# A change to a kernel

A Trainium2 kernel in Tile. Each change is traced through the code before it is run; then its result is given, and at the end why.

## The inputs

From the reference program:

~~~python
D_MODEL = 1024
BATCH = 1
SEQ = 512
DEPTH = 2
D_PLE = 256
HEAD_DIM = 64
N_HEADS_SGU = 4
N_HEADS_RET = 6
N_HEADS_FOX = 6
W_SGU = N_HEADS_SGU * HEAD_DIM
W_RET = N_HEADS_RET * HEAD_DIM
W_FOX = N_HEADS_FOX * HEAD_DIM
D_MIX = W_SGU + W_RET + W_FOX
CHUNK = 128
D_FF = 4 * D_MODEL
CONV_WIDTH = 3
ROPE_BASE = 10000.0
RMS_EPS = 1e-6
IN_SPLIT_SIZES = (W_SGU, W_SGU, W_RET, W_RET, W_RET, W_RET, W_FOX, W_FOX, W_FOX, N_HEADS_FOX)
N_IN = sum(IN_SPLIT_SIZES)
IN_SPLIT_POINTS = tuple(int(v) for v in np.cumsum(IN_SPLIT_SIZES)[:-1])
kernel_name = "hymba_style_sgu_retention_fox_block"
_drawn_inputs = setup_inputs
def setup_inputs(seed: int = 0) -> dict:
    key = jax.random.key(seed)
    ks = jax.random.split(key, 24)
    f32 = jnp.float32
    def nrm(k, shape, scale):
        return jax.random.normal(k, shape, f32) * scale
    def gain(k, shape):
        return 1.0 + 0.05 * jax.random.normal(k, shape, f32)
    return {
        "x": nrm(ks[0], (BATCH, SEQ, D_MODEL), 1.0),
        "p": nrm(ks[1], (DEPTH, BATCH, SEQ, D_PLE), 1.0),
        "positions": jnp.broadcast_to(jnp.arange(SEQ, dtype=jnp.int32)[None, :], (BATCH, SEQ)),
        "mix_pre_g": gain(ks[2], (DEPTH, D_MODEL)),
        "w_in": nrm(ks[3], (DEPTH, D_MODEL, N_IN), D_MODEL ** -0.5),
        "sgu_v_g": gain(ks[4], (DEPTH, N_HEADS_SGU, HEAD_DIM)),
        "sgu_w": nrm(ks[5], (DEPTH, N_HEADS_SGU, CHUNK, CHUNK), CHUNK ** -0.5),
        "sgu_b": 1.0 + 0.01 * jax.random.normal(ks[6], (DEPTH, N_HEADS_SGU, CHUNK), f32),
        "fox_b_f": 3.0 + 0.5 * jax.random.normal(ks[7], (DEPTH, N_HEADS_FOX), f32),
        "w_o": nrm(ks[8], (DEPTH, D_MIX, D_MODEL), D_MIX ** -0.5),
        "mix_post_g": gain(ks[9], (DEPTH, D_MODEL)),
        "ffn_pre_g": gain(ks[10], (DEPTH, D_MODEL)),
        "w_gate": nrm(ks[11], (DEPTH, D_MODEL, D_FF), D_MODEL ** -0.5),
        "w_up": nrm(ks[12], (DEPTH, D_MODEL, D_FF), D_MODEL ** -0.5),
        "conv_w": nrm(ks[13], (DEPTH, CONV_WIDTH, D_FF), CONV_WIDTH ** -0.5),
        "conv_b": nrm(ks[14], (DEPTH, D_FF), 0.01),
        "w_down": nrm(ks[15], (DEPTH, D_FF, D_MODEL), D_FF ** -0.5),
        "ffn_post_g": gain(ks[16], (DEPTH, D_MODEL)),
        "ple_pre_g": gain(ks[17], (DEPTH, D_MODEL)),
        "w_ple_gate": nrm(ks[18], (DEPTH, D_MODEL, D_MODEL), D_MODEL ** -0.5),
        "w_ple_proj": nrm(ks[19], (DEPTH, D_PLE, D_MODEL), D_PLE ** -0.5),
        "ple_post_g": gain(ks[20], (DEPTH, D_MODEL)),
    }
def setup_inputs(seed=0):
    import zlib
    import numpy as np
    out = dict(_drawn_inputs(seed))
    spreads = {}
    factors = {'sgu_v_g': 94.059, 'sgu_b': 200.0, 'conv_b': 8.0, 'ple_pre_g': 4.199, 'fox_b_f': 26.28}
    for name, (base, spread) in spreads.items():
        noise = np.random.default_rng([zlib.crc32(name.encode()), seed]).standard_normal(out[name].shape)
        drawn = base * np.exp(spread * noise) if base else spread * noise
        out[name] = __import__('jax').numpy.asarray(drawn.astype(out[name].dtype))
    for name, factor in factors.items():
        out[name] = (out[name] * factor).astype(out[name].dtype)
    return out
~~~

## The kernel

This version passes the check below.

~~~python
from contextlib import ExitStack
import numpy as np
import concourse.bass as bass
import concourse.tile as tile
from concourse import mybir
F32 = mybir.dt.float32
F32R = mybir.dt.float32r
BF16 = mybir.dt.bfloat16
I32 = mybir.dt.int32
AF = mybir.ActivationFunctionType
ALU = mybir.AluOpType
AX = mybir.AxisListType
P = 128
D = 1024
S = 512
NCH = 4
DEPTH = 2
KB = 8
DFF = 4096
NIN = 3206
EPS = 1e-6
C_U, C_V, C_RQ, C_RK, C_RV, C_RG, C_FQ, C_FK, C_FV, C_FF = 0, 256, 512, 896, 1280, 1664, 2048, 2432, 2816, 3200
MAGIC = 0x5F3759DF - (1 << 22) - (1 << 31)
ROUND = 12582912.0
def two_pi_parts():
    import math
    from decimal import Decimal
    left = Decimal("6.28318530717958647692528676655900576839433879875021")
    parts = []
    for k in range(4):
        m, e = math.frexp(float(left))
        q = math.floor(m * 64) / 64 if k < 3 else m
        c = float(np.float32(math.ldexp(q, e)))
        parts.append(c)
        left -= Decimal(c)
    parts.append(float(np.float32(float(left))))
    return parts
def constants():
    idx = np.arange(P, dtype=np.float64)
    lg = np.log(1.0 - 2.0 ** (-5.0 - np.arange(6, dtype=np.float64)))
    diff = idx[None, :] - idx[:, None]
    decay = np.where(diff >= 0, np.exp(lg[:, None, None] * np.maximum(diff, 0.0)), 0.0) / 8.0
    qdec = np.exp(lg[:, None] * (idx + 1.0))
    kdec = np.exp(lg[:, None] * (P - 1.0 - idx)) / 8.0
    cd = np.exp(lg * P)
    hf = np.repeat(np.arange(2), 64)
    c = {}
    c["ident"] = np.eye(P)
    c["decay"] = decay.transpose(1, 0, 2).reshape(P, 6 * P)
    c["qdec"] = np.stack([qdec[2 * p + hf] for p in range(3)], 1).reshape(P, 3 * P)
    c["kdec"] = kdec.T
    c["cd"] = np.stack([cd[2 * p + hf] for p in range(3)], 1)
    c["invf"] = (10000.0 ** (-np.arange(32, dtype=np.float64) / 32))[np.arange(P) % 32][:, None]
    c["cum"] = np.concatenate([(idx[:, None] <= idx[None, :]).astype(np.float64), np.ones((P, 384))], 1)
    c["mask"] = np.where(idx[None, :] <= idx[:, None], 0.0, -1e30)
    return {k: np.ascontiguousarray(v.astype(np.float32)) for k, v in c.items()}
def body(ctx, tc, a, out, dbg=None):
    nc = tc.nc
    V, A, G, T = nc.vector, nc.scalar, nc.gpsimd, nc.tensor
    cp = ctx.enter_context(tc.tile_pool(name="cp", bufs=1))
    wp = ctx.enter_context(tc.tile_pool(name="wp", bufs=1))
    pp = ctx.enter_context(tc.tile_pool(name="pp", bufs=8, space=bass.MemoryType.PSUM))
    def bank(name="ps"):
        return pp.tile([P, 512], F32, tag="ps", name=name)
    def wk(name, shape=(P, 512), dt=F32):
        return wp.tile(list(shape), dt, tag="wk", name=name, bufs=11)
    def small(name, n, dt=F32, bufs=4):
        return wp.tile([P, n], dt, tag=f"{name}_{n}", name=name, bufs=bufs)
    def const(name, q=G):
        ap = a["c_" + name]
        t = cp.tile(list(ap.shape), F32, name="k_" + name)
        q.dma_start(out=t, in_=ap)
        return t
    x = cp.tile([P, NCH, D], F32, name="x")
    xv = a["x"][0].rearrange("(c p) d -> p c d", p=P)
    for c in range(NCH):
        nc.sync.dma_start(out=x[:, c, :], in_=xv[:, c, :])
    def gain(name, l):
        t = wp.tile([P, D], F32, tag="gbc", name=f"{name}{l}", bufs=2)
        G.dma_start(out=t, in_=a[name][l:l + 1, :].to_broadcast([P, D]))
        return t
    g_first = gain("mix_pre_g", 0)
    ident = const("ident")
    invf = const("invf")
    posi = wk("posi", dt=I32)
    G.dma_start(out=posi, in_=a["positions"][0:1, :].to_broadcast([P, S]))
    mask = wk("mask", (P, P))
    G.dma_start(out=mask, in_=a["c_mask"])
    decay = const("decay")
    qdec = const("qdec")
    kdec = const("kdec")
    cd = const("cd")
    cum = const("cum")
    ident_b = cp.tile([P, P], BF16, name="ident_b")
    mask_b = cp.tile([P, P], BF16, name="mask_b")
    V.tensor_copy(ident_b, ident)
    V.tensor_copy(mask_b, mask)
    sinT = cp.tile([P, S], F32, name="sinT")
    cosT = cp.tile([P, S], F32, name="cosT")
    def rotary_tables():
        ang = wk("ang")
        n = wk("angn")
        V.tensor_copy(ang, posi)
        V.tensor_scalar(out=ang, in0=ang, scalar1=invf[:, 0:1], scalar2=None, op0=ALU.mult)
        V.tensor_scalar(out=n, in0=ang, scalar1=float(1.0 / (2.0 * np.pi)), scalar2=ROUND, op0=ALU.mult, op1=ALU.add)
        V.tensor_scalar(out=n, in0=n, scalar1=-ROUND, scalar2=None, op0=ALU.add)
        for part in two_pi_parts():
            V.scalar_tensor_tensor(out=ang, in0=n, scalar=-part, in1=ang, op0=ALU.mult, op1=ALU.add)
        V.tensor_scalar(out=ang, in0=ang, scalar1=3.1415925, scalar2=-3.1415925, op0=ALU.min, op1=ALU.max)
        A.activation(sinT, ang, AF.Sin)
        V.scalar_tensor_tensor(out=n, in0=ang, scalar=-1.0, in1=ang, op0=ALU.mult, op1=ALU.max)
        V.tensor_scalar(out=n, in0=n, scalar1=-1.0, scalar2=float(np.pi / 2), op0=ALU.mult, op1=ALU.add)
        A.activation(cosT, n, AF.Sin)
    def rstd(parts, n, width=1, eng=None):
        e = eng or V
        vh = small("vh", width)
        if len(parts) == 2:
            e.tensor_tensor(out=vh, in0=parts[0], in1=parts[1], op=ALU.add)
            src = vh
        else:
            src = parts[0]
        e.tensor_scalar(out=vh, in0=src, scalar1=0.5 / n, scalar2=0.5 * EPS, op0=ALU.mult, op1=ALU.add)
        y = small("y", width)
        yi = y.bitcast(I32)
        e.tensor_scalar(out=yi, in0=vh.bitcast(I32), scalar1=1, scalar2=None, op0=ALU.logical_shift_right)
        e.tensor_scalar(out=yi, in0=yi, scalar1=-1, scalar2=MAGIC, op0=ALU.mult, op1=ALU.add)
        t = small("t", width)
        for _ in range(3):
            if width == 1:
                e.tensor_scalar(out=t, in0=y, scalar1=y[:, 0:1], scalar2=vh[:, 0:1], op0=ALU.mult, op1=ALU.mult)
                e.tensor_scalar(out=y, in0=t, scalar1=1.5, scalar2=y[:, 0:1], op0=ALU.subtract, op1=ALU.mult)
            else:
                e.tensor_tensor(out=t, in0=y, in1=y, op=ALU.mult)
                e.tensor_tensor(out=t, in0=t, in1=vh, op=ALU.mult)
                e.scalar_tensor_tensor(out=y, in0=t, scalar=1.5, in1=y, op0=ALU.subtract, op1=ALU.mult)
        return y
    def junk():
        return wp.tile([P, D], BF16, tag="junk", name="junk", bufs=1)
    def split(dst_hi, dst_lo, src):
        A.copy(dst_hi, src)
        V.tensor_tensor(out=dst_lo, in0=src, in1=dst_hi.bitcast(F32), op=ALU.subtract)
    def new_hT():
        return wp.tile([P, 2, KB, S], F32R, tag="hT", name="hT")
    def norm_chunk(c, g, hT):
        ss = small("ss", 1)
        A.activation(junk(), x[:, c, :], AF.Square, accum_out=ss)
        r = rstd([ss], D)
        for hf in range(2):
            cs = slice(hf * 512, hf * 512 + 512)
            h = wk("h")
            V.scalar_tensor_tensor(out=h, in0=x[:, c, cs], scalar=r[:, 0:1], in1=g[:, cs], op0=ALU.mult, op1=ALU.mult)
            ps = bank("hps")
            for k in range(4):
                T.transpose(ps[:, k * P:(k + 1) * P], h[:, k * P:(k + 1) * P], ident)
            pv = ps.rearrange("p (k t) -> p k t", k=4)
            ks, ts = slice(hf * 4, hf * 4 + 4), slice(c * P, c * P + P)
            split(hT[:, 0, ks, ts], hT[:, 1, ks, ts], pv)
    def post_chunk(c, halves, g):
        ss, fg = [], []
        for hf, src in enumerate(halves):
            s1 = small("s1", 1)
            A.activation(junk()[:, 0:512], src, AF.Square, accum_out=s1)
            f = wk("fg")
            V.tensor_tensor(out=f, in0=src, in1=g[:, hf * 512:hf * 512 + 512], op=ALU.mult)
            ss.append(s1)
            fg.append(f)
        r = rstd(ss, D)
        for hf in range(2):
            cs = slice(hf * 512, hf * 512 + 512)
            V.scalar_tensor_tensor(out=x[:, c, cs], in0=fg[hf], scalar=r[:, 0:1], in1=x[:, c, cs], op0=ALU.mult, op1=ALU.add)
    def raw_tile():
        return wp.tile([P, 1024], F32, tag="raw", name="raw", bufs=3)
    def whl_tile():
        return wp.tile([P, 2, 512], F32R, tag="whl", name="whl", bufs=8)
    def fm_unit(w, col):
        raw = raw_tile()
        nc.sync.dma_start(out=raw.rearrange("p (k n) -> p k n", k=KB), in_=w[:, col:col + P].rearrange("(k p) n -> p k n", p=P))
        ts = []
        for hf in range(2):
            t = whl_tile()
            split(t[:, 0, :], t[:, 1, :], raw[:, hf * 512:hf * 512 + 512])
            ts.append(t)
        return lambda k, i: ts[k // 4][:, i, (k % 4) * P:(k % 4) * P + P]
    def tm_units(w, row, col, n, nk):
        units = []
        for k in range(0, nk, 2):
            raw = raw_tile()
            rv = raw.rearrange("p (k n) -> p k n", k=2)
            r0 = row + k * P
            nc.sync.dma_start(out=rv[:, :, 0:n], in_=w[r0:r0 + 2 * P, col:col + n].rearrange("(k p) n -> p k n", p=P))
            for j in range(2):
                t = whl_tile()
                split(t[:, 0, 0:n], t[:, 1, 0:n], rv[:, j, 0:n])
                units.append(t)
        return units
    def mm3(ps, l_hi, l_lo, r_hi, r_lo, first, last):
        T.matmul(ps, lhsT=l_hi, rhs=r_hi, start=first, stop=False)
        T.matmul(ps, lhsT=l_hi, rhs=r_lo, start=False, stop=False)
        T.matmul(ps, lhsT=l_lo, rhs=r_hi, start=False, stop=last)
    def tm_mm(ps, act, k, c, u, n, first, last):
        ts = slice(c * P, c * P + P)
        mm3(ps[:, 0:n], act[:, 0, k, ts], act[:, 1, k, ts], u[:, 0, 0:n], u[:, 1, 0:n], first, last)
    def fm_mm(ps, act, w, t0, t1):
        for k in range(KB):
            mm3(ps[:, t0:t1], w(k, 0), w(k, 1), act[:, 0, k, t0:t1], act[:, 1, k, t0:t1], k == 0, k == KB - 1)
    def tm_chunk_major(act, units, n, done):
        nk = len(units)
        for c in range(NCH):
            ps = bank()
            for k in range(nk):
                tm_mm(ps, act, k, c, units[k], n, k == 0, k == nk - 1)
            done(c, ps)
    def to_concat(cc, blk, o):
        ps = bank("cps")
        for c in range(NCH):
            T.transpose(ps[:, c * P:(c + 1) * P], o[:, c * P:(c + 1) * P], ident)
        split(cc[:, 0, blk, :], cc[:, 1, blk, :], ps)
    def mixers(l, hT):
        w_in = a["w_in"][l]
        big = wp.tile([P, 4096], F32, tag="big", name="mixb")
        a16 = wp.tile([P, 4096], F32, tag="a16", name="mixa")
        rv = big[:, 0:1536].rearrange("p (c n) -> p c n", c=NCH)
        sg = big[:, 1536:3072].rearrange("p (c n) -> p c n", c=NCH)
        au = big[:, 3072:4096].rearrange("p (c n) -> p c n", c=NCH)
        fv = a16[:, 0:1536].rearrange("p (c n) -> p c n", c=NCH)
        av = a16[:, 1536:2560].rearrange("p (c n) -> p c n", c=NCH)
        cst = a16[0:6, 2560:4096].rearrange("p (r t) -> p r t", r=3)
        cc = wp.tile([P, 2, KB, S], F32R, tag="act", name="cc")
        wn = wk("sguw")
        G.dma_start(out=wn.rearrange("p (h s) -> p h s", h=4), in_=a["sgu_w"][l].rearrange("h t s -> t h s"))
        G.affine_select(out=wn, in_=wn, pattern=[[0, 4], [-1, P]], compare_op=ALU.is_ge, fill=0.0, base=0, channel_multiplier=1)
        ps = bank("wtps")
        for h in range(4):
            T.transpose(ps[:, h * P:(h + 1) * P], wn[:, h * P:(h + 1) * P], ident)
        wT = wp.tile([P, 512], F32, tag="wT", name="wT")
        A.copy(wT, ps)
        sb = wk("sgub", (P, P))
        G.dma_start(out=sb[0:4, :], in_=a["sgu_b"][l])
        ps = bank("sbps")
        T.transpose(ps[:, 0:4], sb[0:4, :], ident[0:4, 0:4])
        bT = small("bT", 4, bufs=2)
        V.tensor_copy(bT, ps[:, 0:4])
        gv = wp.tile([P, 256], F32, tag="gv", name="gv")
        G.dma_start(out=gv, in_=a["sgu_v_g"][l].rearrange("h d -> (h d)").unsqueeze(0).to_broadcast([P, 256]))
        fb = small("fb", 6, bufs=2)
        G.dma_start(out=fb, in_=a["fox_b_f"][l:l + 1, :].to_broadcast([P, 6]))
        def uv_done(c, ps):
            A.activation(au[:, c, :], ps[:, 0:256], AF.Gelu_apprx_tanh)
            A.activation(av[:, c, :], ps[:, 256:512], AF.Gelu_apprx_tanh)
        tm_chunk_major(hT, tm_units(w_in, 0, C_U, 512, KB), 512, uv_done)
        tm_chunk_major(hT, tm_units(w_in, 0, C_RV, 384, KB), 384, lambda c, ps: V.tensor_copy(rv[:, c, :], ps[:, 0:384]))
        ss = small("ss16", 16, bufs=2)
        for hf in range(2):
            sq = wk("sq")
            src = a16[:, 1536 + hf * 512:1536 + hf * 512 + 512]
            A.activation(sq, src, AF.Square)
            V.tensor_reduce(out=ss[:, hf * 8:hf * 8 + 8], in_=sq.rearrange("p (g d) -> p g d", d=64), axis=AX.X, op=ALU.add)
        r16 = rstd([ss], 64, 16)
        for c in range(NCH):
            v3 = av[:, c, :].rearrange("p (h d) -> p h d", h=4)
            V.tensor_tensor(out=v3, in0=v3, in1=r16[:, c * 4:c * 4 + 4].unsqueeze(2).to_broadcast([P, 4, 64]), op=ALU.mult)
            V.tensor_tensor(out=av[:, c, :], in0=av[:, c, :], in1=gv, op=ALU.mult)
        oa = [wk("oa") for _ in range(2)]
        for c2 in range(2):
            ps = bank("sps")
            pv = ps.rearrange("p (c h d) -> p c h d", c=2, h=4)
            for c in range(2):
                for h in range(4):
                    T.matmul(pv[:, c, h, :], lhsT=wT[:, h * P:(h + 1) * P], rhs=av[:, c2 * 2 + c, h * 64:h * 64 + 64], start=True, stop=True)
            for h in range(4):
                ov = oa[h // 2].rearrange("p (c s d) -> p c s d", c=NCH, s=2)
                V.scalar_tensor_tensor(
                    out=ov[:, c2 * 2:c2 * 2 + 2, h % 2, :], in0=pv[:, :, h, :], scalar=bT[:, h:h + 1],
                    in1=au[:, c2 * 2:c2 * 2 + 2, h * 64:h * 64 + 64], op0=ALU.add, op1=ALU.mult)
        for b in range(2):
            to_concat(cc, b, oa[b])
        tm_chunk_major(hT, tm_units(w_in, 0, C_RG, 384, KB), 384, lambda c, ps: A.activation(sg[:, c, :], ps[:, 0:384], AF.Silu))
        lf = small("lf", 24)
        lfv = lf.rearrange("p (c h) -> p c h", c=NCH)
        def fv_done(c, ps):
            A.copy(fv[:, c, :], ps[:, 0:384])
            V.tensor_tensor(out=lfv[:, c, :], in0=ps[:, 384:390], in1=fb, op=ALU.add)
        tm_chunk_major(hT, tm_units(w_in, 0, C_FV, 390, KB), 390, fv_done)
        e, z, z2, q = (small(n, 24) for n in ("e", "z", "z2", "q"))
        V.scalar_tensor_tensor(out=e, in0=lf, scalar=-1.0, in1=lf, op0=ALU.mult, op1=ALU.max)
        A.activation(e, e, AF.Exp, scale=-1.0)
        V.tensor_scalar(out=z, in0=e, scalar1=2.0, scalar2=None, op0=ALU.add)
        V.reciprocal(z, z)
        V.tensor_tensor(out=z, in0=z, in1=e, op=ALU.mult)
        V.tensor_tensor(out=z2, in0=z, in1=z, op=ALU.mult)
        V.tensor_scalar(out=q, in0=z2, scalar1=1.0 / 17, scalar2=None, op0=ALU.mult)
        for d in (15, 13, 11, 9, 7, 5, 3):
            V.scalar_tensor_tensor(out=q, in0=q, scalar=1.0 / d, in1=z2, op0=ALU.add, op1=ALU.mult)
        V.scalar_tensor_tensor(out=q, in0=q, scalar=1.0, in1=z, op0=ALU.add, op1=ALU.mult)
        V.tensor_scalar(out=lf, in0=lf, scalar1=0.0, scalar2=None, op0=ALU.min)
        V.scalar_tensor_tensor(out=lf, in0=q, scalar=-2.0, in1=lf, op0=ALU.mult, op1=ALU.add)
        if dbg:
            dbg(f"lf{l}", lf)
        ps = bank("cumps")
        for c in range(NCH):
            T.matmul(ps[0:6, c * P:512], lhsT=lfv[:, c, :], rhs=cum[:, 0:512 - c * P], start=c == 0, stop=c == NCH - 1)
        A.copy(cst[:, 0, :], ps[0:6, :])
        V.memset(cst[:, 1, :], 1.0)
        A.mul(cst[:, 2, :], ps[0:6, :], -1.0)
        def fox_proj(p):
            tiles = []
            for i, c0 in enumerate((C_FQ, C_FK)):
                w = fm_unit(w_in, c0 + p * P)
                ps = bank("fps")
                fm_mm(ps, hT, w, 0, S)
                for s in range(2):
                    t = wk("fq" if i == 0 else "fk")
                    if i == 0:
                        A.mul(t[0:64, :], ps[s * 64:s * 64 + 64, :], 0.125)
                    else:
                        A.copy(t[0:64, :], ps[s * 64:s * 64 + 64, :])
                    h = 2 * p + s
                    G.dma_start(out=t[64:66, :], in_=cst[h:h + 1, i:i + 2, :])
                    tiles.append(t)
            return tiles
        def fox_attend(p, tiles):
            o = wk("fo")
            ov = o.rearrange("p (c s d) -> p c s d", c=NCH, s=2)
            for s in range(2):
                h = 2 * p + s
                q, k = tiles[s], tiles[2 + s]
                nm, den = small("nm", 4), small("den", 4)
                ops = bank("ops")
                for c in range(NCH):
                    n = (c + 1) * P
                    ps = bank("sps")
                    T.matmul(ps[:, 0:n], lhsT=q[0:66, c * P:n], rhs=k[0:66, 0:n], start=True, stop=False)
                    T.matmul(ps[:, c * P:n], lhsT=ident_b, rhs=mask_b, start=False, stop=True)
                    V.tensor_reduce(out=nm[:, c:c + 1], in_=ps[:, 0:n], axis=AX.X, op=ALU.max, negate=True)
                    e = wk("pe")
                    A.activation(e[:, 0:n], ps[:, 0:n], AF.Exp, bias=nm[:, c:c + 1], accum_out=den[:, c:c + 1])
                    tp = bank("tps")
                    for j in range(c + 1):
                        T.transpose(tp[:, j * P:(j + 1) * P], e[:, j * P:(j + 1) * P], ident)
                    et = wk("pt")
                    (A.copy if c % 2 else V.tensor_copy)(et[:, 0:n], tp[:, 0:n])
                    for j in range(c + 1):
                        T.matmul(ops[:, c * 64:c * 64 + 64], lhsT=et[:, j * P:(j + 1) * P], rhs=fv[:, j, h * 64:h * 64 + 64], start=j == 0, stop=j == c)
                V.reciprocal(den, den)
                V.tensor_tensor(out=ov[:, :, s, :], in0=ops[:, 0:256].rearrange("p (c d) -> p c d", c=NCH), in1=den.unsqueeze(2).to_broadcast([P, NCH, 64]), op=ALU.mult)
            to_concat(cc, 5 + p, o)
        def ret_proj(p):
            res = []
            for c0 in (C_RQ, C_RK):
                w = fm_unit(w_in, c0 + p * P)
                ps = bank("rps")
                fm_mm(ps, hT, w, 0, S)
                r, m = wk("rr"), wk("rm")
                for s in (0, 64):
                    A.mul(r[s:s + 32, :], ps[s + 32:s + 64, :], -1.0)
                    A.copy(r[s + 32:s + 64, :], ps[s:s + 32, :])
                V.tensor_tensor(out=m, in0=ps, in1=cosT, op=ALU.mult)
                V.tensor_tensor(out=r, in0=r, in1=sinT, op=ALU.mult)
                V.tensor_tensor(out=m, in0=m, in1=r, op=ALU.add)
                res.append(m)
            return res
        def ret_core(p, q, k):
            inn = []
            for s in range(2):
                fs = slice(s * 64, s * 64 + 64)
                ps = bank("ips")
                for c in range(NCH):
                    T.matmul(ps[:, c * P:(c + 1) * P], lhsT=k[fs, c * P:(c + 1) * P], rhs=q[fs, c * P:(c + 1) * P], start=True, stop=True)
                t = wk("inn")
                h = 2 * p + s
                V.tensor_tensor(out=t.rearrange("p (c t) -> p c t", c=NCH), in0=ps.rearrange("p (c t) -> p c t", c=NCH),
                                in1=decay[:, h * P:(h + 1) * P].unsqueeze(1).to_broadcast([P, NCH, P]), op=ALU.mult)
                inn.append(t)
            ps = bank("kps")
            for c in range(NCH - 1):
                T.transpose(ps[:, c * P:(c + 1) * P], k[:, c * P:(c + 1) * P], ident)
            kt = wk("kt")
            for s in range(2):
                h = 2 * p + s
                kv = kt[:, 0:384].rearrange("p (c s d) -> p c s d", c=3, s=2)[:, :, s, :]
                V.tensor_scalar(out=kv, in0=ps[:, 0:384].rearrange("p (c s d) -> p c s d", c=3, s=2)[:, :, s, :], scalar1=kdec[:, h:h + 1], scalar2=None, op0=ALU.mult)
            qd = wk("qd")
            V.tensor_tensor(out=qd.rearrange("p (c t) -> p c t", c=NCH), in0=q.rearrange("p (c t) -> p c t", c=NCH),
                            in1=qdec[:, p * P:(p + 1) * P].unsqueeze(1).to_broadcast([P, NCH, P]), op=ALU.mult)
            kvp = bank("kvps")
            for c in range(NCH - 1):
                for s in range(2):
                    h = 2 * p + s
                    T.matmul(kvp[s * 64:s * 64 + 64, c * 64:c * 64 + 64], lhsT=kt[:, c * P + s * 64:c * P + s * 64 + 64], rhs=rv[:, c, h * 64:h * 64 + 64], start=True, stop=True)
            R = wk("R")
            V.tensor_copy(R[:, 0:64], kvp[:, 0:64])
            for c in (1, 2):
                V.scalar_tensor_tensor(out=R[:, c * 64:c * 64 + 64], in0=R[:, c * 64 - 64:c * 64], scalar=cd[:, p:p + 1], in1=kvp[:, c * 64:c * 64 + 64], op0=ALU.mult, op1=ALU.add)
            ops = [bank("rops") for _ in range(2)]
            for c in range(NCH):
                for s in range(2):
                    h = 2 * p + s
                    fs = slice(s * 64, s * 64 + 64)
                    dst = ops[s][:, c * 64:c * 64 + 64]
                    T.matmul(dst, lhsT=inn[s][:, c * P:(c + 1) * P], rhs=rv[:, c, h * 64:h * 64 + 64], start=True, stop=c == 0)
                    if c:
                        T.matmul(dst, lhsT=qd[fs, c * P:(c + 1) * P], rhs=R[fs, c * 64 - 64:c * 64], start=False, stop=True)
            sq = wk("rsq")
            for s in range(2):
                A.activation(sq[:, s * 256:s * 256 + 256], ops[s][:, 0:256], AF.Square)
            ss = small("ss8", 8, bufs=2)
            V.tensor_reduce(out=ss, in_=sq.rearrange("p (g d) -> p g d", d=64), axis=AX.X, op=ALU.add)
            r8 = rstd([ss], 64, 8)
            o = wk("ro")
            ov = o.rearrange("p (c s d) -> p c s d", c=NCH, s=2)
            sv = sg[:, :, p * P:(p + 1) * P].rearrange("p c (s d) -> p c s d", s=2)
            for s in range(2):
                V.tensor_tensor(out=ov[:, :, s, :], in0=ops[s][:, 0:256].rearrange("p (c d) -> p c d", c=NCH), in1=r8[:, s * 4:s * 4 + 4].unsqueeze(2).to_broadcast([P, NCH, 64]), op=ALU.mult)
            V.tensor_tensor(out=ov, in0=ov, in1=sv, op=ALU.mult)
            to_concat(cc, 2 + p, o)
        f0 = fox_proj(0)
        r0 = ret_proj(0)
        fox_attend(0, f0)
        f1 = fox_proj(1)
        ret_core(0, *r0)
        fox_attend(1, f1)
        r1 = ret_proj(1)
        f2 = fox_proj(2)
        ret_core(1, *r1)
        fox_attend(2, f2)
        r2 = ret_proj(2)
        ret_core(2, *r2)
        if dbg:
            dbg(f"cc{l}", cc.bitcast(F32))
        return cc
    def out_proj(l, cc, g, nxt):
        w = a["w_o"][l]
        order = (0, 1, 5, 6, 7, 2, 3, 4)
        first = [bank("wo0") for _ in range(NCH)]
        for i, k in enumerate(order):
            raw = raw_tile()
            nc.sync.dma_start(out=raw[:, 0:512], in_=w[k * P:(k + 1) * P, 0:512])
            u = whl_tile()
            split(u[:, 0, :], u[:, 1, :], raw[:, 0:512])
            for c in range(NCH):
                tm_mm(first[c], cc, k, c, u, 512, i == 0, i == KB - 1)
        def done(c, ps):
            post_chunk(c, (first[c], ps), g)
            nxt(c)
        tm_chunk_major(cc, tm_units(w, 0, 512, 512, KB), 512, done)
    def ffn(l, hT, g, nxt):
        cpar = wk("cpar")
        G.dma_start(out=cpar[0:96, 0:P], in_=a["conv_w"][l].rearrange("j (b f) -> (j b) f", f=P))
        G.dma_start(out=cpar[96:128, 0:P], in_=a["conv_b"][l].rearrange("(b f) -> b f", f=P))
        ps = bank("cpps")
        T.transpose(ps[:, 0:P], cpar[:, 0:P], ident)
        cw = wp.tile([P, 4, 32], F32, tag="cw", name="cw")
        V.tensor_copy(cw, ps[:, 0:P].rearrange("p (j b) -> p j b", j=4))
        facc = wp.tile([P, NCH, D], F32, tag="big", name="facc")
        for q in range(4):
            act = wp.tile([P, 2, KB, S], F32R, tag="act", name="act")
            def finish(b, gps, ups):
                B = q * KB + b
                cv = wk("cv")
                A.activation(cv, gps, AF.Identity, bias=cw[:, 3, B:B + 1], scale=cw[:, 2, B:B + 1])
                V.scalar_tensor_tensor(out=cv[:, 1:S], in0=gps[:, 0:S - 1], scalar=cw[:, 1, B:B + 1], in1=cv[:, 1:S], op0=ALU.mult, op1=ALU.add)
                V.scalar_tensor_tensor(out=cv[:, 2:S], in0=gps[:, 0:S - 2], scalar=cw[:, 0, B:B + 1], in1=cv[:, 2:S], op0=ALU.mult, op1=ALU.add)
                A.activation(cv, cv, AF.Gelu_apprx_tanh)
                V.tensor_tensor(out=cv, in0=cv, in1=ups, op=ALU.mult)
                split(act[:, 0, b, :], act[:, 1, b, :], cv)
            b = 0
            if q == 0:
                ws = []
                for b in range(2):
                    ws.append(fm_unit(a["w_gate"][l], b * P))
                    ws.append(fm_unit(a["w_up"][l], b * P))
                pss = [bank("gu") for _ in range(4)]
                for t0 in (0, 256):
                    for w, ps in zip(ws, pss):
                        fm_mm(ps, hT, w, t0, t0 + 256)
                finish(0, pss[0], pss[1])
                finish(1, pss[2], pss[3])
                b = 2
            while b < KB:
                col = (q * KB + b) * P
                w = fm_unit(a["w_gate"][l], col)
                gps = bank("gps")
                fm_mm(gps, hT, w, 0, S)
                w = fm_unit(a["w_up"][l], col)
                ups = bank("ups")
                fm_mm(ups, hT, w, 0, S)
                finish(b, gps, ups)
                b += 1
            wd = a["w_down"][l]
            for hf in range(2):
                cs = slice(hf * 512, hf * 512 + 512)
                if q == 3 and hf == 1:
                    def done(c, ps):
                        V.tensor_tensor(out=facc[:, c, 512:1024], in0=ps, in1=facc[:, c, 512:1024], op=ALU.add)
                        post_chunk(c, (facc[:, c, 0:512], facc[:, c, 512:1024]), g)
                        nxt(c)
                    tm_chunk_major(act, tm_units(wd, q * 1024, 512, 512, KB), 512, done)
                    continue
                units = tm_units(wd, q * 1024, hf * 512, 512, KB)
                banks = [bank("dn") for _ in range(NCH)]
                for k in range(KB):
                    for c in range(NCH):
                        tm_mm(banks[c], act, k, c, units[k], 512, k == 0, k == KB - 1)
                for c in range(NCH):
                    if q == 0:
                        A.copy(facc[:, c, cs], banks[c])
                    else:
                        V.tensor_tensor(out=facc[:, c, cs], in0=banks[c], in1=facc[:, c, cs], op=ALU.add)
    def ple_embed(l):
        pT = [wk("pT", (P, 512), F32R) for _ in range(4)]
        for c2 in range(2):
            pr = wk("pr")
            prv = pr.rearrange("p (c n) -> p c n", c=2)
            G.dma_start(out=prv, in_=a["p"][l, 0, c2 * 256:c2 * 256 + 256, :].rearrange("(c p) n -> p c n", p=P))
            for k in range(2):
                ps = bank("pps")
                for c in range(2):
                    T.transpose(ps[:, c * P:(c + 1) * P], prv[:, c, k * P:(k + 1) * P], ident)
                ts = slice(c2 * 256, c2 * 256 + 256)
                split(pT[2 * k][:, ts], pT[2 * k + 1][:, ts], ps[:, 0:256])
        e = wp.tile([P, NCH, D], F32, tag="a16", name="e")
        for hf in range(2):
            units = tm_units(a["w_ple_proj"][l], 0, hf * 512, 512, 2)
            for c in range(NCH):
                ps = bank("eps")
                ts = slice(c * P, c * P + P)
                for k in range(2):
                    mm3(ps, pT[2 * k][:, ts], pT[2 * k + 1][:, ts], units[k][:, 0, :], units[k][:, 1, :], k == 0, k == 1)
                A.copy(e[:, c, hf * 512:hf * 512 + 512], ps)
        return e
    def ple(l, hT, e, g, nxt):
        w = a["w_ple_gate"][l]
        sums = {}
        for hf in range(2):
            cs = slice(hf * 512, hf * 512 + 512)
            def done(c, ps):
                sgm = wk("sgm")
                A.activation(sgm, ps, AF.Sigmoid)
                V.tensor_tensor(out=e[:, c, cs], in0=e[:, c, cs], in1=sgm, op=ALU.mult)
                if hf:
                    post_chunk(c, (e[:, c, 0:512], e[:, c, 512:1024]), g)
                    nxt(c)
            tm_chunk_major(hT, tm_units(w, 0, hf * 512, 512, KB), 512, done)
    ov = out[0].rearrange("(c p) d -> p c d", p=P)
    hT = new_hT()
    for c in range(NCH):
        norm_chunk(c, g_first, hT)
    rotary_tables()
    for l in range(DEPTH):
        cc = mixers(l, hT)
        g_post, g_pre = gain("mix_post_g", l), gain("ffn_pre_g", l)
        hT = new_hT()
        out_proj(l, cc, g_post, lambda c: norm_chunk(c, g_pre, hT))
        if dbg:
            dbg(f"x1_{l}", x)
        g_post, g_pre2 = gain("ffn_post_g", l), gain("ple_pre_g", l)
        hT2 = None
        holder = {}
        def after_ffn(c):
            if "h" not in holder:
                holder["h"] = new_hT()
            norm_chunk(c, g_pre2, holder["h"])
        ffn(l, hT, g_post, after_ffn)
        if dbg:
            dbg(f"x2_{l}", x)
        e = ple_embed(l)
        g_post = gain("ple_post_g", l)
        if l + 1 < DEPTH:
            g_pre3 = gain("mix_pre_g", l + 1)
            nh = {}
            def after_ple(c):
                if "h" not in nh:
                    nh["h"] = new_hT()
                norm_chunk(c, g_pre3, nh["h"])
            ple(l, holder["h"], e, g_post, after_ple)
            hT = nh["h"]
        else:
            ple(l, holder["h"], e, g_post, lambda c: nc.sync.dma_start(out=ov[:, c, :], in_=x[:, c, :]))
_INS = ["x", "p", "positions", "mix_pre_g", "w_in", "sgu_v_g", "sgu_w", "sgu_b", "fox_b_f", "w_o", "mix_post_g",
        "ffn_pre_g", "w_gate", "w_up", "conv_w", "conv_b", "w_down", "ffn_post_g", "ple_pre_g", "w_ple_gate",
        "w_ple_proj", "ple_post_g"]
def kernel(**inputs):
    import concourse.bacc as _bacc
    from concourse.bass_utils import run_bass_kernel_spmd as _run
    nc = _bacc.Bacc("TRN2", target_bir_lowering=False, num_devices=1)
    arrays, aps = {}, {}
    given = {n: np.ascontiguousarray(inputs[n]) for n in _INS}
    given.update({"c_" + n: v for n, v in constants().items()})
    for n, v in given.items():
        arrays[f"in_{n}_dram"] = v
        aps[n] = nc.dram_tensor(f"in_{n}_dram", v.shape, mybir.dt.from_np(v.dtype), kind="ExternalInput").ap()
    out = nc.dram_tensor("out_0_dram", (1, S, D), F32, kind="ExternalOutput").ap()
    with tile.TileContext(nc) as tc:
        with ExitStack() as ctx:
            body(ctx, tc, aps, out)
    r = _run(nc, [arrays], core_ids=[0])
    return r.results[0]["out_0_dram"]
~~~

## The check

Each version is built for the chip and then run in the instruction-level simulator with its race detector on. The run must end, and the outputs must be finite and agree with the reference within bounds. A version can fail by a data race, a semaphore race, a deadlock, NaN or inf, wrong values, a read of memory that it has not written, or a refusal by the build. The simulator fills memory that was never written with NaN and refuses most reads of bytes that still belong to an earlier tile. Tile gives a tile its slot at its first write; tiles of one tag take their slots in the order in which the code first writes them, while other ready work may be reordered; a deadlock over slots is found when the kernel is built.

## Change 1, to the kernel above

~~~diff
--- before.py
+++ after.py
@@ -1,5 +1,6 @@
 from contextlib import ExitStack
 import numpy as np
+import concourse.bacc as bacc
 import concourse.bass as bass
 import concourse.tile as tile
 from concourse import mybir
@@ -22,6 +23,222 @@
 C_U, C_V, C_RQ, C_RK, C_RV, C_RG, C_FQ, C_FK, C_FV, C_FF = 0, 256, 512, 896, 1280, 1664, 2048, 2432, 2816, 3200
 MAGIC = 0x5F3759DF - (1 << 22) - (1 << 31)
 ROUND = 12582912.0
+class Plan:
+    HOP = 90
+    RATE = {"PE": 2.4, "ACT": 1.4, "DVE": 0.96, "POOL": 0.5}
+    FIXED = {"PE": 4, "ACT": 160, "DVE": 68, "POOL": 100, "SP": 60}
+    def __init__(self):
+        self.ops = []
+        self.tiles = {}
+        self.real = {}
+        self.scratch = bacc.Bacc("TRN2", target_bir_lowering=False, num_devices=1)
+    def pool(self, pool, psum=False):
+        def tile_(shape, dt, tag, name, bufs):
+            key = f"t{len(self.tiles)}"
+            self.tiles[key] = [tag, bufs, [], psum, lambda: pool.tile(shape, dt, tag=tag, name=name, bufs=bufs), dt]
+            return self.scratch.dram_tensor(key, shape, dt, kind="Internal").ap()
+        return tile_
+    def map(self, v):
+        if not isinstance(v, bass.AP) or v.tensor.name not in self.tiles:
+            return v
+        key = v.tensor.name
+        if key not in self.real:
+            self.real[key] = self.tiles[key][4]()
+        t = self.real[key]
+        if v.dtype != self.tiles[key][5]:
+            t = t.bitcast(v.dtype)
+        return bass.AP(t.tensor, v.offset, v.ap)
+    def engine(self, name, eng):
+        plan = self
+        class Engine:
+            def __getattr__(self, method):
+                def record(*args, **kw):
+                    plan.record(name, getattr(eng, method), method, args, kw)
+                return record
+        return Engine()
+    @staticmethod
+    def region(ap):
+        dims = [tuple(d) for d in ap.ap]
+        step, parts = dims[0]
+        p0, f0 = divmod(ap.offset, step) if step else (0, ap.offset)
+        runs = [(f0, f0 + 1)]
+        for st, n in reversed(dims[1:]):
+            if st == 0 or n == 1:
+                continue
+            lo, hi = runs[0]
+            if len(runs) == 1 and st <= hi - lo:
+                runs = [(lo, hi + st * (n - 1))]
+            else:
+                runs = [(a + i * st, b + i * st) for i in range(n) for a, b in runs]
+        return p0, p0 + parts, runs
+    @staticmethod
+    def overlap(a, b):
+        if a[0] >= b[1] or b[0] >= a[1]:
+            return False
+        return any(x0 < y1 and y0 < x1 for x0, x1 in a[2] for y0, y1 in b[2])
+    def record(self, engine, fn, method, args, kw):
+        i = len(self.ops)
+        outs, ins = [], []
+        first = True
+        for k, v in [(None, v) for v in args] + list(kw.items()):
+            if not isinstance(v, bass.AP):
+                continue
+            is_out = k in ("out", "accum_out") or (k is None and first)
+            if k is None:
+                first = False
+            (outs if is_out else ins).append(v)
+        deps, news, used = set(), [], []
+        for aps, write in ((ins, False), (outs, True)):
+            for ap in aps:
+                name = ap.tensor.name
+                if name not in self.tiles:
+                    continue
+                t = self.tiles[name]
+                used.append(name)
+                if not t[2]:
+                    news.append(name)
+                r = self.region(ap)
+                for j, w, q in t[2]:
+                    if (write or w) and j != i and j not in deps and self.overlap(r, q):
+                        deps.add(j)
+                t[2].append((i, write, r))
+        self.ops.append((engine, fn, args, kw, deps, news, used, self.cost(engine, method, outs, ins, kw), i))
+    def cost(self, engine, method, outs, ins, kw):
+        if "dma" in method:
+            n = 4.0
+            for d in outs[0].shape:
+                n *= d
+            return self.FIXED["SP"], n
+        n = 1
+        for d in outs[0].shape[1:]:
+            n *= d
+        if method in ("tensor_reduce",):
+            n = 1
+            for d in ins[0].shape[1:]:
+                n *= d
+        c = self.FIXED[engine]
+        if engine == "PE":
+            if method == "transpose":
+                return 108, 0
+            dt = kw["lhsT"].dtype
+            if dt == F32R:
+                return max(n, 256) / 2.4 + 2, 0
+            return n * (4 if dt == F32 else 1) / 2.4 + 4, 0
+        rate = self.RATE[engine]
+        if method == "reciprocal":
+            rate /= 8
+        if engine == "DVE" and method in ("tensor_copy",) and not self.tiles[ins[0].tensor.name][3]:
+            rate *= 2
+        return c + n / rate, 0
+    def issue(self):
+        import heapq
+        ops = self.ops
+        n = len(ops)
+        left = [0] * n
+        users = [[] for _ in range(n)]
+        for i, o in enumerate(ops):
+            left[i] = len(o[4])
+            for j in o[4]:
+                users[j].append(i)
+        uses = {}
+        for o in ops:
+            for t in set(o[6]):
+                uses[t] = uses.get(t, 0) + 1
+        fifo, slots = {}, {}
+        for o in ops:
+            for t in o[5]:
+                tag, bufs = self.tiles[t][0], self.tiles[t][1]
+                fifo.setdefault(tag, []).append(t)
+                slots.setdefault(tag, [0] * bufs)
+        head = {tag: 0 for tag in fifo}
+        ready_at = [0.0] * n
+        names = ("PE", "ACT", "DVE", "POOL", "SP")
+        free = {e: 0.0 for e in names}
+        waiting = {e: [] for e in names}
+        ready = {e: [] for e in names}
+        done_at = [0.0] * n
+        dma_free = 0.0
+        order = []
+        parked = {}
+        taken = {}
+        finish = []
+        def offer(i, now):
+            o = ops[i]
+            at = ready_at[i]
+            new = [t for t in dict.fromkeys(o[6]) if t not in taken]
+            for t in new:
+                tag = self.tiles[t][0]
+                if fifo[tag][head[tag]] != t or not slots[tag]:
+                    parked.setdefault(tag, []).append(i)
+                    return
+            for t in new:
+                tag = self.tiles[t][0]
+                taken[t] = max(at, heapq.heappop(slots[tag]))
+                head[tag] += 1
+            at = max([at, now] + [taken[t] for t in o[6]])
+            heapq.heappush(waiting[o[0]], (at, o[8], i))
+            for t in new:
+                unpark(self.tiles[t][0], now)
+        def unpark(tag, now):
+            for k in sorted(parked.pop(tag, [])):
+                offer(k, now)
+        def complete(i, now):
+            for t in set(ops[i][6]):
+                uses[t] -= 1
+                if not uses[t]:
+                    tag = self.tiles[t][0]
+                    heapq.heappush(slots[tag], now)
+                    unpark(tag, now)
+            for j in users[i]:
+                if ops[i][0] != "PE" or ops[j][0] != "PE":
+                    release(j, now)
+        def release(j, now):
+            left[j] -= 1
+            ready_at[j] = max(ready_at[j], now)
+            if not left[j]:
+                offer(j, now)
+        for i in range(n):
+            if not left[i]:
+                offer(i, 0.0)
+        now = 0.0
+        while len(order) < n:
+            progress = False
+            for e in names:
+                while waiting[e] and waiting[e][0][0] <= now:
+                    _, pr, i = heapq.heappop(waiting[e])
+                    heapq.heappush(ready[e], (pr, i))
+                if ready[e] and free[e] <= now:
+                    _, i = heapq.heappop(ready[e])
+                    busy, nbytes = ops[i][7]
+                    free[e] = now + busy
+                    end = now + busy + self.HOP
+                    if nbytes:
+                        dma_free = max(dma_free, now + 700) + nbytes / 330.0
+                        end = dma_free + 1400
+                    order.append(i)
+                    heapq.heappush(finish, (end, i))
+                    if e == "PE":
+                        for j in users[i]:
+                            if ops[j][0] == "PE":
+                                release(j, now + busy)
+                    progress = True
+            if progress:
+                continue
+            nxt = [finish[0][0]] if finish else []
+            for e in names:
+                if ready[e]:
+                    nxt.append(free[e])
+                elif waiting[e]:
+                    nxt.append(max(free[e], waiting[e][0][0]))
+            t = min(x for x in nxt)
+            now = max(now, t)
+            while finish and finish[0][0] <= now:
+                _, i = heapq.heappop(finish)
+                complete(i, now)
+        self.span = now
+        for i in order:
+            o = ops[i]
+            o[1](*[self.map(v) for v in o[2]], **{k: self.map(v) for k, v in o[3].items()})
 def two_pi_parts():
     import math
     from decimal import Decimal
@@ -56,27 +273,30 @@
     return {k: np.ascontiguousarray(v.astype(np.float32)) for k, v in c.items()}
 def body(ctx, tc, a, out, dbg=None):
     nc = tc.nc
-    V, A, G, T = nc.vector, nc.scalar, nc.gpsimd, nc.tensor
+    plan = Plan()
+    V, A, G, T, SY = (plan.engine(n, e) for n, e in (
+        ("DVE", nc.vector), ("ACT", nc.scalar), ("POOL", nc.gpsimd), ("PE", nc.tensor), ("SP", nc.sync)))
     cp = ctx.enter_context(tc.tile_pool(name="cp", bufs=1))
     wp = ctx.enter_context(tc.tile_pool(name="wp", bufs=1))
     pp = ctx.enter_context(tc.tile_pool(name="pp", bufs=8, space=bass.MemoryType.PSUM))
+    cpt, wpt, ppt = plan.pool(cp), plan.pool(wp), plan.pool(pp, True)
     def bank(name="ps"):
-        return pp.tile([P, 512], F32, tag="ps", name=name)
+        return ppt([P, 512], F32, tag="ps", name=name, bufs=8)
     def wk(name, shape=(P, 512), dt=F32):
-        return wp.tile(list(shape), dt, tag="wk", name=name, bufs=11)
+        return wpt(list(shape), dt, tag="wk", name=name, bufs=11)
     def small(name, n, dt=F32, bufs=4):
-        return wp.tile([P, n], dt, tag=f"{name}_{n}", name=name, bufs=bufs)
+        return wpt([P, n], dt, tag=f"{name}_{n}", name=name, bufs=bufs)
     def const(name, q=G):
         ap = a["c_" + name]
-        t = cp.tile(list(ap.shape), F32, name="k_" + name)
+        t = cpt(list(ap.shape), F32, tag="k_" + name, name="k_" + name, bufs=1)
         q.dma_start(out=t, in_=ap)
         return t
-    x = cp.tile([P, NCH, D], F32, name="x")
+    x = cpt([P, NCH, D], F32, tag="x", name="x", bufs=1)
     xv = a["x"][0].rearrange("(c p) d -> p c d", p=P)
     for c in range(NCH):
-        nc.sync.dma_start(out=x[:, c, :], in_=xv[:, c, :])
+        SY.dma_start(out=x[:, c, :], in_=xv[:, c, :])
     def gain(name, l):
-        t = wp.tile([P, D], F32, tag="gbc", name=f"{name}{l}", bufs=2)
+        t = wpt([P, D], F32, tag="gbc", name=f"{name}{l}", bufs=2)
         G.dma_start(out=t, in_=a[name][l:l + 1, :].to_broadcast([P, D]))
         return t
     g_first = gain("mix_pre_g", 0)
@@ -91,12 +311,12 @@
     kdec = const("kdec")
     cd = const("cd")
     cum = const("cum")
-    ident_b = cp.tile([P, P], BF16, name="ident_b")
-    mask_b = cp.tile([P, P], BF16, name="mask_b")
+    ident_b = cpt([P, P], BF16, tag="ident_b", name="ident_b", bufs=1)
+    mask_b = cpt([P, P], BF16, tag="mask_b", name="mask_b", bufs=1)
     V.tensor_copy(ident_b, ident)
     V.tensor_copy(mask_b, mask)
-    sinT = cp.tile([P, S], F32, name="sinT")
-    cosT = cp.tile([P, S], F32, name="cosT")
+    sinT = cpt([P, S], F32, tag="sinT", name="sinT", bufs=1)
+    cosT = cpt([P, S], F32, tag="cosT", name="cosT", bufs=1)
     def rotary_tables():
         ang = wk("ang")
         n = wk("angn")
@@ -135,12 +355,12 @@
                 e.scalar_tensor_tensor(out=y, in0=t, scalar=1.5, in1=y, op0=ALU.subtract, op1=ALU.mult)
         return y
     def junk():
-        return wp.tile([P, D], BF16, tag="junk", name="junk", bufs=1)
+        return wpt([P, D], BF16, tag="junk", name="junk", bufs=1)
     def split(dst_hi, dst_lo, src):
         A.copy(dst_hi, src)
         V.tensor_tensor(out=dst_lo, in0=src, in1=dst_hi.bitcast(F32), op=ALU.subtract)
     def new_hT():
-        return wp.tile([P, 2, KB, S], F32R, tag="hT", name="hT")
+        return wpt([P, 2, KB, S], F32R, tag="hT", name="hT", bufs=1)
     def norm_chunk(c, g, hT):
         ss = small("ss", 1)
         A.activation(junk(), x[:, c, :], AF.Square, accum_out=ss)
@@ -169,12 +389,12 @@
             cs = slice(hf * 512, hf * 512 + 512)
             V.scalar_tensor_tensor(out=x[:, c, cs], in0=fg[hf], scalar=r[:, 0:1], in1=x[:, c, cs], op0=ALU.mult, op1=ALU.add)
     def raw_tile():
-        return wp.tile([P, 1024], F32, tag="raw", name="raw", bufs=3)
+        return wpt([P, 1024], F32, tag="raw", name="raw", bufs=3)
     def whl_tile():
-        return wp.tile([P, 2, 512], F32R, tag="whl", name="whl", bufs=8)
+        return wpt([P, 2, 512], F32R, tag="whl", name="whl", bufs=8)
     def fm_unit(w, col):
         raw = raw_tile()
-        nc.sync.dma_start(out=raw.rearrange("p (k n) -> p k n", k=KB), in_=w[:, col:col + P].rearrange("(k p) n -> p k n", p=P))
+        SY.dma_start(out=raw.rearrange("p (k n) -> p k n", k=KB), in_=w[:, col:col + P].rearrange("(k p) n -> p k n", p=P))
         ts = []
         for hf in range(2):
             t = whl_tile()
@@ -187,7 +407,7 @@
             raw = raw_tile()
             rv = raw.rearrange("p (k n) -> p k n", k=2)
             r0 = row + k * P
-            nc.sync.dma_start(out=rv[:, :, 0:n], in_=w[r0:r0 + 2 * P, col:col + n].rearrange("(k p) n -> p k n", p=P))
+            SY.dma_start(out=rv[:, :, 0:n], in_=w[r0:r0 + 2 * P, col:col + n].rearrange("(k p) n -> p k n", p=P))
             for j in range(2):
                 t = whl_tile()
                 split(t[:, 0, 0:n], t[:, 1, 0:n], rv[:, j, 0:n])
@@ -217,22 +437,22 @@
         split(cc[:, 0, blk, :], cc[:, 1, blk, :], ps)
     def mixers(l, hT):
         w_in = a["w_in"][l]
-        big = wp.tile([P, 4096], F32, tag="big", name="mixb")
-        a16 = wp.tile([P, 4096], F32, tag="a16", name="mixa")
+        big = wpt([P, 4096], F32, tag="big", name="mixb", bufs=1)
+        a16 = wpt([P, 4096], F32, tag="a16", name="mixa", bufs=1)
         rv = big[:, 0:1536].rearrange("p (c n) -> p c n", c=NCH)
         sg = big[:, 1536:3072].rearrange("p (c n) -> p c n", c=NCH)
         au = big[:, 3072:4096].rearrange("p (c n) -> p c n", c=NCH)
         fv = a16[:, 0:1536].rearrange("p (c n) -> p c n", c=NCH)
         av = a16[:, 1536:2560].rearrange("p (c n) -> p c n", c=NCH)
         cst = a16[0:6, 2560:4096].rearrange("p (r t) -> p r t", r=3)
-        cc = wp.tile([P, 2, KB, S], F32R, tag="act", name="cc")
+        cc = wpt([P, 2, KB, S], F32R, tag="act", name="cc", bufs=1)
         wn = wk("sguw")
         G.dma_start(out=wn.rearrange("p (h s) -> p h s", h=4), in_=a["sgu_w"][l].rearrange("h t s -> t h s"))
         G.affine_select(out=wn, in_=wn, pattern=[[0, 4], [-1, P]], compare_op=ALU.is_ge, fill=0.0, base=0, channel_multiplier=1)
         ps = bank("wtps")
         for h in range(4):
             T.transpose(ps[:, h * P:(h + 1) * P], wn[:, h * P:(h + 1) * P], ident)
-        wT = wp.tile([P, 512], F32, tag="wT", name="wT")
+        wT = wpt([P, 512], F32, tag="wT", name="wT", bufs=1)
         A.copy(wT, ps)
         sb = wk("sgub", (P, P))
         G.dma_start(out=sb[0:4, :], in_=a["sgu_b"][l])
@@ -240,7 +460,7 @@
         T.transpose(ps[:, 0:4], sb[0:4, :], ident[0:4, 0:4])
         bT = small("bT", 4, bufs=2)
         V.tensor_copy(bT, ps[:, 0:4])
-        gv = wp.tile([P, 256], F32, tag="gv", name="gv")
+        gv = wpt([P, 256], F32, tag="gv", name="gv", bufs=1)
         G.dma_start(out=gv, in_=a["sgu_v_g"][l].rearrange("h d -> (h d)").unsqueeze(0).to_broadcast([P, 256]))
         fb = small("fb", 6, bufs=2)
         G.dma_start(out=fb, in_=a["fox_b_f"][l:l + 1, :].to_broadcast([P, 6]))
@@ -434,7 +654,7 @@
         first = [bank("wo0") for _ in range(NCH)]
         for i, k in enumerate(order):
             raw = raw_tile()
-            nc.sync.dma_start(out=raw[:, 0:512], in_=w[k * P:(k + 1) * P, 0:512])
+            SY.dma_start(out=raw[:, 0:512], in_=w[k * P:(k + 1) * P, 0:512])
             u = whl_tile()
             split(u[:, 0, :], u[:, 1, :], raw[:, 0:512])
             for c in range(NCH):
@@ -449,11 +669,11 @@
         G.dma_start(out=cpar[96:128, 0:P], in_=a["conv_b"][l].rearrange("(b f) -> b f", f=P))
         ps = bank("cpps")
         T.transpose(ps[:, 0:P], cpar[:, 0:P], ident)
-        cw = wp.tile([P, 4, 32], F32, tag="cw", name="cw")
+        cw = wpt([P, 4, 32], F32, tag="cw", name="cw", bufs=1)
         V.tensor_copy(cw, ps[:, 0:P].rearrange("p (j b) -> p j b", j=4))
-        facc = wp.tile([P, NCH, D], F32, tag="big", name="facc")
+        facc = wpt([P, NCH, D], F32, tag="big", name="facc", bufs=1)
         for q in range(4):
-            act = wp.tile([P, 2, KB, S], F32R, tag="act", name="act")
+            act = wpt([P, 2, KB, S], F32R, tag="act", name="act", bufs=1)
             def finish(b, gps, ups):
                 B = q * KB + b
                 cv = wk("cv")
@@ -518,7 +738,7 @@
                     T.transpose(ps[:, c * P:(c + 1) * P], prv[:, c, k * P:(k + 1) * P], ident)
                 ts = slice(c2 * 256, c2 * 256 + 256)
                 split(pT[2 * k][:, ts], pT[2 * k + 1][:, ts], ps[:, 0:256])
-        e = wp.tile([P, NCH, D], F32, tag="a16", name="e")
+        e = wpt([P, NCH, D], F32, tag="a16", name="e", bufs=1)
         for hf in range(2):
             units = tm_units(a["w_ple_proj"][l], 0, hf * 512, 512, 2)
             for c in range(NCH):
@@ -575,14 +795,14 @@
             ple(l, holder["h"], e, g_post, after_ple)
             hT = nh["h"]
         else:
-            ple(l, holder["h"], e, g_post, lambda c: nc.sync.dma_start(out=ov[:, c, :], in_=x[:, c, :]))
+            ple(l, holder["h"], e, g_post, lambda c: SY.dma_start(out=ov[:, c, :], in_=x[:, c, :]))
+    plan.issue()
 _INS = ["x", "p", "positions", "mix_pre_g", "w_in", "sgu_v_g", "sgu_w", "sgu_b", "fox_b_f", "w_o", "mix_post_g",
         "ffn_pre_g", "w_gate", "w_up", "conv_w", "conv_b", "w_down", "ffn_post_g", "ple_pre_g", "w_ple_gate",
         "w_ple_proj", "ple_post_g"]
 def kernel(**inputs):
-    import concourse.bacc as _bacc
     from concourse.bass_utils import run_bass_kernel_spmd as _run
-    nc = _bacc.Bacc("TRN2", target_bir_lowering=False, num_devices=1)
+    nc = bacc.Bacc("TRN2", target_bir_lowering=False, num_devices=1)
     arrays, aps = {}, {}
     given = {n: np.ascontiguousarray(inputs[n]) for n in _INS}
     given.update({"c_" + n: v for n, v in constants().items()})
~~~

### Trace

1. The diff, in order.
 - Import: `bacc` moves to module level.
 - `Plan`: `pool` hands out scratch DRAM access patterns, `record` stores calls and dependencies, `cost` times them, `issue` simulates the engines and emits the calls in simulated order, and `map` swaps in the real tiles.
 - `body`: V, A, G, T and SY become recorders.
 - Every `tile()` call goes through `cpt`, `wpt` or `ppt` with the old tags, shapes and counts (ps 8, wk 11, whl 8, raw 3, the single ones 1).
 - All `nc.sync` DMAs become `SY`. `plan.issue()` ends `body`. `kernel` uses the module-level `bacc`.

2. Are outputs told from inputs? `is_out = k in ("out", "accum_out") or (k is None and first)`. `T.matmul(ps, lhsT=..., rhs=...)` makes ps the output. `A.activation(e[:, 0:n], ps[:, 0:n], AF.Exp, bias=nm..., accum_out=den...)` gives e and den as outputs, ps and nm as inputs. `V.memset(cst[:, 1, :], 1.0)` and `V.reciprocal(z, z)` also classify correctly. In-place use records the read and then the write, and `j != i` avoids a self-edge. This closes.

3. Are regions wide enough for the data? For `ops[s][:, c*64:c*64+64]` the dims are [512,128],[1,64]; at c=1 the run is (64,128), at c=2 (128,192). For `cst[h:h+1, i:i+2, :]` the row comes from `divmod(offset, 4096)`, with runs at 2560+512i. For `kt` with s=0, runs of 64 at step 128 appear. A stride-zero broadcast is skipped after its single element. Byte overlap is covered for reads and writes.

4. Does `map` preserve addresses? Scratch and real tiles have the same shape, so offset and steps carry over. `dst_hi.bitcast(F32)` and `y.bitcast(I32)` are 4 bytes to 4 bytes and go through `t.bitcast`. BF16 tiles are never bitcast. Constants and inputs outside `self.tiles` pass unchanged. Each tile is created once, through `self.real`.

5. Can the slot model wedge? `offer` takes a tile only when it heads its tag's list and a slot exists. For the earliest unissued operation in program order, all earlier first uses have been issued, so its tile reaches the head, and only earlier tiles hold slots, as in the old order. No call introduces two new tiles of one tag: junk and ss, for example, have different tags. Slots return only after every user has completed in the model, so the emitted order has at most `bufs` tiles live. A deadlock is not seen.

6. Are first writes still before reads? Each reader depends on every overlapping earlier writer. Unwritten columns of `e` or `kt` are still not read. The x chunks written by DMA are followed by `norm_chunk` reads of the same run. This closes.

7. What about state outside the bytes? The Trainium skill's PSUM page says a first matmul of a group clears the written bits of the whole 2 KiB bank in the quadrants it covers, not only its columns. The graph has edges only for overlapping columns. Which banks hold several accumulating groups?
 - `tm_mm` and score banks: every matmul overlaps the group's columns, so they are ordered.
 - `cumps`: columns c*128:512 all overlap, so ordered.
 - `ips`, `kvps` and the SGU bank: single-matmul groups, where nothing accumulates.
 - fox `ops`: four groups of 1, 2, 3 and 4 matmuls.
 - `rops`: per s, four column groups; c=1,2,3 have two matmuls.
 - the first FFN pairs: groups 0:256 and 256:512 in one bank, 24 matmuls each.

8. Trace `rops`, bank s=0. c=1: `T.matmul(dst, lhsT=inn[s]..., start=True, stop=c == 0)` needs inn and rv. Its partner `lhsT=qd..., rhs=R[fs, 0:64], start=False` also needs qd and R. c=2's start, columns 128:192, needs only inn and rv; it has no edge to c=1's partner. While the partner is unready, the `ready["PE"]` heap yields c=2's start. It clears the bits for 64:128; the partner then overwrites the inn term instead of adding to it. In the old program order the two were adjacent.

9. Does the timing let this happen? An fp32 matmul of 64 columns costs 64*4/2.4+4, about 111 ns. With DVE dedicated to this block: kt second half ends at 0, qd runs to about 600, R's copy to about 735, visible at 825. PE finishes kvp near 480, then issues c0s0, c0s1, c1s0, c1s1 to about 925. Then c1's partners are ready, before c2's start. So the idle case just holds.

10. Correction to any comfort from step 9: the R chain has a hole. `R[:, 64:128]` reads the previous R columns, so it is ready only HOP=90 after that op ends. In the hole DVE takes any ready later work, such as a weight split (about 600 ns) or a fox reduction. R column group 1 then becomes visible around 1500. PE has issued c2s0 and c2s1 by about 1370, finds their partners unready, and issues c3s0 with `start=True`. That clears c2's columns in bank 0. Lower-index DVE work of more than about 100 ns before R's copy can do the same at c=1. There are six such blocks, interleaved with fox heads, projections and splits.

11. Does a later mechanism restore the order? `o[1](...)` calls the real engine in simulated order, so program order for TensorE becomes the interleaved order. TensorE matmuls start and complete in program order by the skill's TensorE page, which preserves the bad sequence. On the chip the data stay finite: an overwrite replaces a sum.

12. Other places with the same missing edge. In fox, et for odd c goes through ACT and for even c through DVE; by the cost model c=2's usually lands after c=1's, but no edge says so. In the FFN pair, 256:512 may start if the second weight half of 0:256 lags. Both are possible, less likely than step 10. PSUM hazards between engines keep Tile's semaphores, so no collision follows.

13. Weighing: slots, regions and byte dependencies hold. The weak access is the accumulating matmul in `rops`, whose bank-wide written bits are not in the graph. The exact schedule was not run in full, so a lucky order remains possible. On the chip, missing retention terms after the norm would be large errors, finite, in `cc` and then in the output. The forecast is wrong values.

Verdict before the run: it gives wrong values (chance of passing: 23 in 100).

### Result

The version passed the check.

## Why change 1 passed

A near version deadlocked:

~~~text
DeadlockException: Deadlock detected!
Tile mixa_1208 (needed by I-2277, InstMemset from kernel.py::230) is waiting for a slot of tag 'a16' of pool 'wp' (bufs=1); all of that tag's slots are held by mixa_119.
Tile ffn_post_g0_568 (needed by I-4227, InstDMACopy from kernel.py::230) is waiting for a slot of tag 'gbc' of pool 'wp' (bufs=2); all of that tag's slots are held by ffn_pre_g0_458, mix_post_g0_457.
Tile fk_286 (needed by I-3014, InstDMACopy from kernel.py::230) is waiting for a slot of tag 'wk' of pool 'wp' (bufs=11); all of that tag's slots are held by cpar_1659, cpar_570, fk_221, fk_222, fk_285, fq_215, fq_216, fq_279, fq_280, fq_361, fq_362.
[cut]
~~~

From that version to this one (the hunks that bear on the fault; 5 others are left out):

~~~diff
--- before.py
+++ after.py
@@ -30,12 +31,22 @@
         self.ops = []
         self.tiles = {}
-        self.offset = 0
-    def pool(self, pool):
-        plan = self
+        self.real = {}
+        self.scratch = bacc.Bacc("TRN2", target_bir_lowering=False, num_devices=1)
+    def pool(self, pool, psum=False):
         def tile_(shape, dt, tag, name, bufs):
-            t = pool.tile(shape, dt, tag=tag, name=name, bufs=bufs)
-            plan.tiles[t.tensor.name] = [tag, bufs, [], 0]
-            return t
+            key = f"t{len(self.tiles)}"
+            self.tiles[key] = [tag, bufs, [], psum, lambda: pool.tile(shape, dt, tag=tag, name=name, bufs=bufs), dt]
+            return self.scratch.dram_tensor(key, shape, dt, kind="Internal").ap()
         return tile_
+    def map(self, v):
+        if not isinstance(v, bass.AP) or v.tensor.name not in self.tiles:
+            return v
+        key = v.tensor.name
+        if key not in self.real:
+            self.real[key] = self.tiles[key][4]()
+        t = self.real[key]
+        if v.dtype != self.tiles[key][5]:
+            t = t.bitcast(v.dtype)
+        return bass.AP(t.tensor, v.offset, v.ap)
     def engine(self, name, eng):
         plan = self
@@ -150,22 +161,22 @@
         order = []
         parked = {}
+        taken = {}
         finish = []
         def offer(i, now):
             o = ops[i]
             at = ready_at[i]
-            for t in o[5]:
+            new = [t for t in dict.fromkeys(o[6]) if t not in taken]
+            for t in new:
                 tag = self.tiles[t][0]
-                if fifo[tag][head[tag]] != t:
+                if fifo[tag][head[tag]] != t or not slots[tag]:
                     parked.setdefault(tag, []).append(i)
                     return
-                if not slots[tag]:
-                    parked.setdefault(tag, []).append(i)
-                    return
-            for t in o[5]:
+            for t in new:
                 tag = self.tiles[t][0]
-                at = max(at, heapq.heappop(slots[tag]))
+                taken[t] = max(at, heapq.heappop(slots[tag]))
                 head[tag] += 1
-            heapq.heappush(waiting[o[0]], (max(at, now), o[8], i))
-            for t in o[5]:
+            at = max([at, now] + [taken[t] for t in o[6]])
+            heapq.heappush(waiting[o[0]], (at, o[8], i))
+            for t in new:
                 unpark(self.tiles[t][0], now)
         def unpark(tag, now):
@@ -228,5 +239,5 @@
         for i in order:
             o = ops[i]
-            o[1](*o[2], **o[3])
+            o[1](*[self.map(v) for v in o[2]], **{k: self.map(v) for k, v in o[3].items()})
 def two_pi_parts():
     import math
~~~

The easiest break is a tile whose later writer touches bytes disjoint from its first recorded writer. `V.memset(cst[:, 1, :], 1.0)` has no overlap dependency on the earlier writes of `mixa`. The second `cpar` DMA, rows 96:128, has none on rows 0:96. The `t[64:66, :]` DMAs depend on `cst` but not on the copy into `t[0:64, :]`.

The near version checked slots only for `o[5]`, tiles whose first recorded access is this op. These writers have none there, so the plan could issue them before it had given their tiles slots. Tile gives a slot at the first emitted write, as the check states, so the slots went out in another order than planned.

The message fits: `mixa_1208` is needed by an InstMemset while `mixa_119` holds the only `a16` slot. `cpar_570` and `cpar_1659`, from both layers, are among eleven `wk` holders while an InstDMACopy waits for `fk_286`. The `gbc` line is likely a consequence.

Now `new = [t for t in dict.fromkeys(o[6]) if t not in taken]` parks any toucher until its tile is at the tag's head and a slot is free. `taken[t]` also holds later touchers to the slot's time. `map` calls `pool.tile` only at emission. Whether that lazy creation was needed by itself is not run.

On a chip. No chip run of this version is shown, and a pass in the simulator leaves that open.

The trace in hindsight. Steps 10 and 13 went wrong: "The weak access is the accumulating matmul in `rops`". That the bank-wide edge is missing is real by the PSUM skill page, and the passing version still lacks it. But harm needs c2's start before c1's second matmul, or the like. The trace assumed a roughly 600 ns DVE op would be ready inside the 90 ns hole, named only kinds of op (a weight split, a fox reduction) without showing one ready then, and did not run the schedule. Its own step 9 kept the pairs in order. With its assumption R's group 1 would be visible near 1561, not 1500. The pass shows no interleaving that mattered to the check; the actual order was not printed. Step 12's fox and FFN cases have the same status.

Step 5 reached a sound result but visited only first uses. It did not test the memset, second `cpar` DMA or `t[64:66, :]` writers, though `o[6]` in `offer` is exactly what covers them.

To carry over. When a kernel reorders its own instructions by a slot model, check that every possible first emitted writer of a tile, disjoint partial writers included, must acquire the slot. Treat a missing PSUM written-bit edge as a possible fault until the issued order is worked out.
